# A change to a kernel

A Trainium2 kernel in raw Bass. Each change is traced through the code before it is run; then its result is given, and at the end why.

## The inputs

From the reference program:

~~~python
D_MODEL = 2048
BATCH = 1
SEQ = 256
DEPTH = 1
N_META = 16
BLOCK_Q = 128
D_MIX = D_MODEL
D_ATTN = D_MIX // 2
D_CONV = D_MIX - D_ATTN
ATTN_HEAD_DIM = 128
N_ATTN_HEADS = D_ATTN // ATTN_HEAD_DIM
CONV_GROUP_DIM = 128
N_CONV_GROUPS = D_CONV // CONV_GROUP_DIM
GROUP_DIM = 128
N_GROUPS = D_MIX // GROUP_DIM
CONV_WIDTH = 3
D_FF = -(-8 * D_MODEL // (3 * 256)) * 256
D_IN = 3 * D_ATTN + 3 * D_CONV + N_ATTN_HEADS
EPS = 1e-6
NEG = -1e30
HEAD_DIM = 128
ATTN_WIDTH = D_MODEL // 2
ATTN_HEADS = ATTN_WIDTH // HEAD_DIM
POOL_WIDTH = D_MODEL // 2
POOL_WINDOWS = (2, 4, 8, 16)
POOL_GROUPS = len(POOL_WINDOWS)
POOL_GROUP_WIDTH = POOL_WIDTH // POOL_GROUPS
DILATED_PATTERNS = ((128, 1), (512, 4), (2048, 16))
SUB_BLOCK = 128
D_FF_2 = 4 * D_MODEL
ROPE_THETA = 10000.0
LN_EPS = 1e-5
DEEPNORM_ALPHA = (2.0 * DEPTH) ** 0.25
DEEPNORM_BETA = (8.0 * DEPTH) ** -0.25
IN_WIDTH = 3 * ATTN_WIDTH + POOL_WIDTH + 2 * D_MODEL
_drawn_inputs = setup_inputs
def setup_inputs(seed=0):
    out = dict(first_inputs(seed))
    for name, value in second_inputs(seed + 1).items():
        if name != "x":
            out[name + "_2"] = value
    return out
def setup_inputs(seed=0):
    import zlib
    import numpy as np
    out = dict(_drawn_inputs(seed))
    spreads = {}
    factors = {'out_gain': 3.715,
     'norm_ffn': 5.068,
     'final_norm': 2.877,
     'pool_scale_2': 4.137,
     'ln_mix_b_2': 2.691,
     'ln_ff_b_2': 2.769}
    for name, (base, spread) in spreads.items():
        noise = np.random.default_rng([zlib.crc32(name.encode()), seed]).standard_normal(out[name].shape)
        drawn = base * np.exp(spread * noise) if base else spread * noise
        out[name] = __import__('jax').numpy.asarray(drawn.astype(out[name].dtype))
    for name, factor in factors.items():
        out[name] = (out[name] * factor).astype(out[name].dtype)
    return out
~~~

## The kernel

This version passes the check below. Parts that the changes do not touch are left out, as marked.

~~~python
from contextlib import ExitStack
import numpy as np
import concourse.bass as bass
from concourse import mybir
F32 = mybir.dt.float32
F32R = mybir.dt.float32r
I32 = mybir.dt.int32
ALU = mybir.AluOpType
ACT = mybir.ActivationFunctionType
AX_X = mybir.AxisListType.X
P = 128
D = 2048
KT = D // P
SEQ = 256
META = 16
TOK = META + SEQ
HEADS = 8
D_FF1 = 5632
D_FF2 = 8192
NEG = -1e30
RMS_EPS = 1e-6
LN_EPS = 1e-5
ALPHA = 2.0 ** 0.25
SCALE = float(P) ** -0.5
UNIT_K = 2
# ... lines 26 to 32 stand in the diff
GROUPS1 = (12, 12, 12, 8)
GROUPS2 = (16, 16, 16, 16)
KEYS1 = (META + P, TOK)
KEYS2 = (P, SEQ)
PARAMS = {}
_at = 0
for _name, _n in (("norm_mix", KT), ("out_gain", KT), ("norm_ffn", KT), ("final_norm", KT),
                  ("conv_w", 24), ("pool_scale", 8), ("ln_mix_g", KT), ("ln_mix_b", KT),
                  ("ln_ff_g", KT), ("ln_ff_b", KT), ("b_f", 1)):
# ... lines 42 to 44 left out
C_IDENT, C_FREQ, C_SIGN, C_RAMP = 0, P, P + 1, P + 2
# ... lines 46 to 49 left out
class Engine:
    def __init__(self, sem):
        self.sem, self.count, self.steps = sem, 0, []
    def do(self, make, *waits):
        self.count += 1
        self.steps.append((waits, make, self.sem, 1))
        return Ticket(self.sem, self.count)
    def quiet(self, make, *waits):
        self.steps.append((waits, make, None, 0))
    def load(self, make, sem, value, *waits):
        self.steps.append((waits, make, sem, 16))
        return Ticket(sem, value)
    def wait(self, *waits):
        self.steps.append((waits, None, None, 0))
    def now(self):
        return Ticket(self.sem, self.count)
    def play(self, eng):
        reached = {}
        for waits, make, sem, by in self.steps:
            for t in waits:
                if t is not None and t.value > reached.get(id(t.sem), 0):
# ... lines 71 to 78 left out
        self.ap, self.free, self.held, self.age = ap, (), False, 0
    def release(self, *tickets):
        self.free, self.held = tickets, False
class Ring:
    def __init__(self, aps):
        self.slots, self.turn = [Slot(a) for a in aps], 0
    def lend(self, aps, *free):
        lent = [Slot(a) for a in aps]
        for s in lent:
            s.free = free
        self.slots += lent
        return lent
    def take_back(self, lent):
        assert not any(s.held for s in lent)
        self.slots = [s for s in self.slots if s not in lent]
        return [t for s in lent for t in s.free]
    def take(self):
        free = [s for s in self.slots if not s.held]
        assert free, "no slot is free"
        s = min(free, key=lambda x: x.age)
        self.turn += 1
        s.age, s.held = self.turn, True
        return s
def two_blocks(nc, w, tokens, params, consts, mask1, mask2, positions, out):
    with ExitStack() as ctx:
# ... lines 104 to 107 left out
        h = sb("h", [P, KT, TOK])
        a_op = sb("a_op", [P, KT, 2, TOK], F32R)
        b_op = sb("b_op", [P, KT, 2, SEQ], F32R)
# ... lines 111 to 113 left out
        q = sb("q", [P, HEADS, SEQ])
        k = sb("k", [P, HEADS, TOK])
        v = sb("v", [P, 3, HEADS * P])
        ytile = sb("ytile", [P, KT, SEQ])
        probs = sb("probs", [P, 2, SEQ + TOK])
        probs_t = sb("probs_t", [P, 2 * SEQ])
        probs_t2 = sb("probs_t2", [META, P])
# ... lines 121 to 124 left out
        row = sb("row", [P, TOK])
# ... lines 126 to 128 left out
        acc = sb("acc", [P, TOK])
        acc2 = sb("acc2", [P, SEQ])
        csum = turn_tab[0:HEADS, 0:TOK]
        cneg = masks[0:HEADS, sum(KEYS1):sum(KEYS1) + TOK]
        cq = sb("cq", [P, 2, HEADS])
        gms = sb("gms", [P, KT, 2])
        work = Ring([sb(f"work{i}", [P, TOK])[:, :] for i in range(8)])
        tiny = Ring([sb(f"tiny{i}", [P, 6, 16])[:, :, :] for i in range(4)])
# ... lines 137 to 144 stand in the diff
        s_h = [sem(f"tokens_landed{i}") for i in range(KT // 2)]
        s_par, s_con, s_mask = sem("params_landed"), sem("consts_landed"), sem("masks_landed")
        s_pos, s_out = sem("positions_landed"), sem("outputs_stored")
        ident = con[:, C_IDENT:C_IDENT + P]
        def p_col(name, i):
            c = PARAMS[name] + i
            return par[:, c:c + 1]
        clock, asked = [0], [0]
        later_work = []
        def later(n, fn):
            asked[0] += 1
            later_work.append((clock[0] + n, asked[0], fn))
# ... lines 157 to 162 left out
        def staged(steps, gap=1):
            if next(steps, None) is not None:
                later(gap, lambda: staged(steps, gap))
        def need(book, key):
            while book.get(key) is None:
# ... lines 168 to 179 left out
        stream("w_in", KT, [0])
        order.extend(("w_f", 0, u, True) for u in range(2))
        stream("w_in", KT, range(1, 12))
        stream("w_out", KT, range(4))
        base = 0
        for n in GROUPS1:
            stream("w_gu", KT, range(base // 2, (base + n) // 2))
# ... lines 187 to 189 left out
        stream("w_in_2", KT, range(10))
        order.extend(("w_pool", 0, u, False) for u in range(2))
        stream("w_in_2", KT, range(10, 12))
# ... lines 193 to 195 left out
        stream("w_in_2", KT, range(12, 16))
# ... lines 197 to 199 left out
        stream("w_out_2", KT, range(4))
        base = 0
        for n in GROUPS2:
            stream("w_ff1", KT, range(base // 4, (base + n) // 4))
# ... lines 204 to 211 left out
        after = dict(zip(split_of, split_of[SPLIT - 1:]))
        loaded, landed, hi_done, lo_done = 0, {}, {}, {}
# ... lines 214 to 222 left out
        def raw_done(n, *readers):
            raw_free[n % RAW] = readers
            raw_read.add(n)
            load_units()
        def split_hi(n):
            if n is not None and n not in hi_done:
                i, j = n % RAW, place[n]
                hi_done[n] = act.do(lambda e: e.copy(w_hi[:, j, :], raw[:, i, :]), landed[n], *split_free[j])
        def split_lo(n):
            if n is not None and n not in lo_done:
                split_hi(n)
                i, j = n % RAW, place[n]
                lo_done[n] = dve.do(lambda e: e.tensor_tensor(
                    w_lo[:, j, :], raw[:, i, :], w_hi[:, j, :].bitcast(F32), ALU.subtract), hi_done[n])
                raw_done(n, hi_done[n], lo_done[n])
        unit_at = [0]
        def product(n_units, kt_of, moving, ready, tiles, width=P * BLOCK):
            per_unit = UNIT // width
            n_tiles = width // P
            banks = [None] * n_tiles
            for n in range(n_units):
                unit = unit_at[0]
                split_lo(unit)
                ahead = after.get(unit)
                j, last = place[unit], n == n_units - 1
                for t in range(n_tiles):
# ... lines 249 to 252 left out
                    cols, finish = tiles[t]
                    n_col = cols.stop - cols.start
                    if n == 0:
                        banks[t] = out_banks.take()
                    bank = banks[t]
                    for i in range(per_unit):
                        start, stop = n == 0 and i == 0, last and i == per_unit - 1
                        kt = kt_of(n, i)
# ... lines 261 to 267 stand in the diff
                                mm.reverse()
                        else:
                            mm = [(bank.ap[:, 0:n_col], wh, a_hi), (bank.ap[:, 0:n_col], wh, a_lo),
                                  (bank.ap[:, 0:n_col], wl, a_hi)]
                        for x, (o, s, m) in enumerate(mm):
                            tail = x == len(mm) - 1
                            def make(e, o=o, s=s, m=m, a=start and x == 0, z=stop and tail):
                                return e.matmul(o, s, m, start=a, stop=z, skip_group_check=True)
                            if tail and (stop or (t == n_tiles - 1 and i == per_unit - 1)):
                                done = pe.do(make, *waits)
                            else:
                                pe.quiet(make, *waits)
                    if last:
                        staged(finish(bank, done))
# ... lines 282 to 284 left out
        def from_a(kt, cols):
            return (a_op[:, kt, 0, cols], a_op[:, kt, 1, cols], a_op[:, kt, :, cols])
        def from_b(kt, cols):
            return (b_op[:, kt, 0, :], b_op[:, kt, 1, :], b_op[:, kt, :, :])
        REAL, ALL, CONV = slice(META, TOK), slice(0, TOK), slice(META - 2, TOK)
        def joined(bank, done):
            s = work.take()
            y = s.ap[:, 0:SEQ]
            t = act.do(lambda e: e.copy(y, bank.ap[:, SEQ:2 * SEQ]), done, *s.free)
            t = dve.do(lambda e: e.tensor_tensor(y, y, bank.ap[:, 0:SEQ], ALU.add), t)
            bank.release(t)
            return s, y, t
        def split_to(dst_hi, dst_lo, src, scale, *waits):
            if scale is None:
                t = act.do(lambda e: e.copy(dst_hi, src), *waits)
                return dve.do(lambda e: e.tensor_tensor(dst_lo, src, dst_hi.bitcast(F32), ALU.subtract), t)
            t = act.do(lambda e: e.activation(dst_hi, src, ACT.Copy, scale=scale), *waits)
            return dve.do(lambda e: e.scalar_tensor_tensor(
                dst_lo, src, scale, dst_hi.bitcast(F32), ALU.mult, ALU.subtract), t)
        def sums_to_rows(bank, col, src, starts, *waits):
            for n, s in enumerate(starts):
                t = pe.do(lambda e, n=n, s=s: e.matmul(bank.ap[:, col + n:col + n + 1], src[:, s:s + P],
                                                       ones[:, 0:1], start=True, stop=True),
                          *waits, *bank.free)
            return t
        def rsqrt(ms, y, scratch, *waits):
            t = dve.do(lambda e: e.reciprocal(scratch, ms), *waits)
            t = act.do(lambda e: e.activation(y, scratch, ACT.Sqrt), t)
            t = dve.do(lambda e: e.tensor_tensor(scratch, y, y, ALU.mult), t)
            t = dve.do(lambda e: e.tensor_tensor(scratch, scratch, ms, ALU.mult), t)
            t = dve.do(lambda e: e.tensor_scalar(scratch, scratch, -0.5, 1.5, ALU.mult, ALU.add), t)
            return dve.do(lambda e: e.tensor_tensor(y, y, scratch, ALU.mult), t)
        def rows_to_bank(bank, cols, starts, at, *waits):
            for col, s in zip(cols, starts):
                d = work.take()
                dg = d.ap[:, 0:P]
                t = dve.do(lambda e, col=col, dg=dg: e.tensor_scalar(dg, ident, col, None, ALU.mult),
                           *waits, *d.free)
                t = pe.do(lambda e, dg=dg, s=s: e.matmul(bank.ap[:, at + s:at + s + P], ones[:, :], dg,
# ... lines 324 to 330 stand in the diff
            ms, y, z = ty.ap[:, 0, 0:n], ty.ap[:, 1, 0:n], ty.ap[:, 2, 0:n]
            t = dve.do(lambda e: e.tensor_scalar(ms, bank.ap[:, 0:n], 1.0 / D, RMS_EPS, ALU.mult, ALU.add),
# ... lines 333 to 345 stand in the diff
            if first:
                acc_ready[0] = act.do(lambda e: e.activation(dst, src, ACT.Square), *waits, pe.now(), pool.now())
                return
            s = work.take()
            t = act.do(lambda e: e.activation(s.ap[:, 0:n], src, ACT.Square), *waits, *s.free)
            acc_ready[0] = pool.do(lambda e: e.tensor_tensor(dst, dst, s.ap[:, 0:n], ALU.add),
                                   t, acc_ready[0])
            s.release(acc_ready[0])
        got_h = []
        def load_h(i):
            got_h.append(sp.load(lambda e: e.dma_start(h[:, 2 * i:2 * i + 2, :], tokens[:, 2 * i:2 * i + 2, :]),
# ... lines 357 to 365 left out
        for i in range(3, KT // 2):
            load_h(i)
        got_con = sp.load(lambda e: e.dma_start(con[:, :], consts), s_con, 16)
        got_mask = sp.load(lambda e: e.dma_start(masks[:, 0:sum(KEYS1)], mask1), s_mask, 16)
        made_ones = pool.do(lambda e: e.memset(ones[:, :], 1.0))
        cleared = pool.do(lambda e: e.memset(probs[:, :, :], 0.0))
        a_ready = {}
        def first_operand(kt):
            a_ready[kt] = split_to(a_op[:, kt, 0, :], a_op[:, kt, 1, :], h[:, kt, :], p_col("norm_mix", kt),
                                   got_h[kt // 2], got_par)
        def first_square(kt):
            add_square(h[:, kt, :], kt == 0, acc[:, :], got_h[kt // 2])
        split_lo(0)
        first_operand(0)
        first_operand(1)
        split_lo(1)
        first_operand(2)
        first_operand(3)
        split_lo(2)
        for kt in range(4, KT):
# ... lines 386 to 395 stand in the diff
            def finish(bank, done):
                while row_ready[0] is None:
                    step()
                k_ready[hd] = dve.do(lambda e: e.tensor_tensor(k[:, hd, :], bank.ap[:, 0:TOK], row[:, :], ALU.mult),
                                     done, row_ready[0])
                bank.release(k_ready[hd])
                yield
            return ALL, finish
        def finish_q(hd):
            def finish(bank, done):
                s, y, t = joined(bank, done)
                yield True
                q_ready[hd] = dve.do(lambda e: e.scalar_tensor_tensor(
                    q[:, hd, :], y, SCALE, row[:, REAL], ALU.mult, ALU.mult), t, row_ready[0])
                s.release(q_ready[hd])
            return REAL, finish
        def to_v(hd, src_slot, src, t, n_full, rest):
            bank = side_banks.take()
            for n in range(n_full):
                t2 = pe.do(lambda e, n=n: e.transpose(bank.ap[:, n * P:(n + 1) * P], src[:, n * P:(n + 1) * P], ident),
                           t, got_con, *bank.free)
            if rest:
                t2 = pe.do(lambda e: e.transpose(bank.ap[0:rest, n_full * P:(n_full + 1) * P],
                                                 src[:, n_full * P:n_full * P + rest], ident))
            src_slot.release(t2)
            f = act.do(lambda e: e.copy(v[:, 0:n_full, hd * P:(hd + 1) * P],
                                        bank.ap[:, 0:n_full * P].rearrange("p (n d) -> p n d", d=P)), t2)
            if rest:
                f = act.do(lambda e: e.copy(v[0:rest, n_full, hd * P:(hd + 1) * P],
                                            bank.ap[0:rest, n_full * P:(n_full + 1) * P]), t2)
            bank.release(f)
            v_ready[hd] = f
        def finish_v(hd):
            def finish(bank, done):
                s = work.take()
                t = dve.do(lambda e: e.tensor_tensor(s.ap, bank.ap[:, 0:TOK], row[:, :], ALU.mult),
                           done, row_ready[0], *s.free)
# ... lines 433 to 435 left out
                to_v(hd, s, s.ap, t, 2, META)
            return ALL, finish
        c_ready = [None]
        H8 = slice(0, HEADS)
        def finish_f(bank, done):
            s1, s2, s3 = work.take(), work.take(), work.take()
            z, e1, m = s1.ap[H8, :], s2.ap[H8, :], s3.ap[H8, :]
            bf = par[H8, PARAMS["b_f"]:PARAMS["b_f"] + 1]
            t = dve.do(lambda e: e.tensor_tensor(z, bank.ap[H8, 0:TOK], row[H8, :], ALU.mult),
                       done, row_ready[0], *s1.free)
            bank.release(t)
            t = dve.do(lambda e: e.tensor_scalar(z, z, bf, None, ALU.add), t)
# ... lines 448 to 452 left out
            t2 = dve.do(lambda e: e.memset(m, 1.0), *s3.free)
            t = dve.do(lambda e: e.tensor_tensor_scan(csum, m, z, 0.0, ALU.mult, ALU.add), t, t2)
# ... lines 455 to 458 left out
            def turn():
# ... lines 460 to 471 left out
        product(2, lambda n, i: 8 * n + i, from_a, a_of, [(ALL, finish_f)], width=P)
# ... lines 473 to 478 left out
        def softmax(slot, spans, t, counts, *more):
            ty = tiny.take()
            mx, l, r = ty.ap[:, 0, 0:2], ty.ap[:, 1, 0:2], ty.ap[:, 2, 0:2]
            for i, (a, n) in enumerate(spans):
                t = dve.do(lambda e, i=i, a=a, n=n: e.reduce_max(mx[:, i:i + 1], slot.ap[:, a:a + n], AX_X), t, *ty.free)
# ... lines 484 to 498 left out
            ty.release(t)
            return t
        y_ready, ms_ready = {}, {}
        def group_square(g):
            s = work.take()
            y = s.ap[:, 0:SEQ]
            t = act.do(lambda e: e.activation(y, ytile[:, g, :], ACT.Square), y_ready[g], *s.free)
            def sums():
                b = side_banks.take()
                t2 = sums_to_rows(b, 0, s.ap, (0, P), t)
                s.release(t2)
                ms_ready[g] = dve.do(lambda e: e.tensor_scalar(gms[:, g, :], b.ap[:, 0:2], 1.0 / P, RMS_EPS,
                                                               ALU.mult, ALU.add), t2)
                b.release(ms_ready[g])
            later(3, sums)
        probs_t_free = [()]
        q_cols = (0, KEYS1[0])
        def head1(hd):
            state = {}
            def scores():
                b, s = side_banks.take(), prob_ring.take()
                sel = con[H8, hd:hd + 1].to_broadcast([HEADS, P])
                for i in range(2):
                    n, o = KEYS1[i], q_cols[i]
                    pe.quiet(lambda e, i=i, n=n, o=o: e.matmul(
                        b.ap[:, o:o + n], q[:, hd, i * P:(i + 1) * P], k[:, hd, 0:n], start=True, stop=False),
                        q_ready[hd], k_ready[hd], *b.free)
                    t = pe.do(lambda e, n=n, o=o: e.matmul(b.ap[:, o:o + n], sel, cneg[:, 0:n],
                                                           start=False, stop=True), c_ready[0])
                spans = ((0, KEYS1[0]), (SEQ, KEYS1[1]))
                for i, (a, n) in enumerate(spans):
                    o = q_cols[i]
                    t = dve.do(lambda e, i=i, a=a, n=n, o=o: e.scalar_tensor_tensor(
                        s.ap[:, a:a + n], b.ap[:, o:o + n], cq[:, i, hd:hd + 1], masks[:, o:o + n],
                        ALU.add, ALU.add), t, c_ready[0], got_mask, cleared, *s.free)
                b.release(t)
# ... lines 535 to 559 stand in the diff
                                             stop=True, skip_group_check=True))
                probs_t_free[0] = (t,)
                y_ready[hd] = act.do(lambda e: e.copy(ytile[:, hd, :], bo.ap[:, 0:SEQ]), t)
# ... lines 563 to 570 stand in the diff
            n = 2 * len(groups)
            ms = gms[:, groups[0]:groups[-1] + 1, :].rearrange("p g i -> p (g i)")
            y, z = ty.ap[:, 1, 0:n], ty.ap[:, 2, 0:n]
            t = rsqrt(ms, y, z, *[ms_ready[g] for g in groups], *ty.free)
            def one(x, g):
                b = side_banks.take()
                t2 = rows_to_bank(b, [ty.ap[:, 1, 2 * x + i:2 * x + i + 1] for i in range(2)], (0, P), 0, t)
                if x == len(groups) - 1:
                    ty.release(dve.now())
                later(1, lambda: scaled_group(g, b, t2))
            def scaled_group(g, b, t2):
                s = work.take()
                yn = s.ap[:, 0:SEQ]
                t3 = dve.do(lambda e: e.tensor_tensor(yn, ytile[:, g, :], b.ap[:, 0:SEQ], ALU.mult), t2, *s.free)
                b.release(t3)
                b_ready[g] = split_to(b_op[:, g, 0, :], b_op[:, g, 1, :], yn, p_col("out_gain", g), t3, *waits)
                s.release(b_ready[g])
            for x, g in enumerate(groups):
# ... lines 589 to 595 stand in the diff
                s = work.take()
                y = s.ap[:, 0:CONV_TOK]
                t = dve.do(lambda e: e.tensor_tensor(y, bank.ap[:, 0:CONV_TOK], row[:, CONV], ALU.mult), done, *s.free)
                bank.release(t)
                if what == "gate_c":
                    conv["gc", j] = (s, y, t)
                    return
                yield True
# ... lines 604 to 608 left out
                o = work.take()
                u = o.ap[:, 0:SEQ]
                t = dve.do(lambda e: e.tensor_scalar(u, y[:, 0:SEQ], p_col("conv_w", j), None, ALU.mult), t, *o.free)
                for tap in (1, 2):
                    t = dve.do(lambda e, tap=tap: e.scalar_tensor_tensor(
                        u, y[:, tap:tap + SEQ], p_col("conv_w", 8 * tap + j), u, ALU.mult, ALU.add), t)
                s.release(t)
                conv["u", j] = (o, u, t)
            def finish_b(bank, done):
                s, y, t = joined(bank, done)
                yield True
                t = pool.do(lambda e: e.tensor_tensor(y, y, row[:, REAL], ALU.mult), t)
# ... lines 621 to 624 left out
                g = HEADS + j
# ... lines 626 to 629 left out
                if j in (3, 7):
                    later(5, lambda: normed_groups(list(range(g - 3, g + 1))))
# ... lines 632 to 636 left out
        def into_h(j, bank, done, first_scale=None):
            hr = h[:, j, REAL]
            old = (h_ready[j],) if j in h_ready else ()
            if first_scale is None:
                t = dve.do(lambda e: e.tensor_tensor(hr, hr, bank.ap[:, 0:SEQ], ALU.add), done, *old)
            else:
                t = dve.do(lambda e: e.scalar_tensor_tensor(hr, hr, first_scale, bank.ap[:, 0:SEQ],
                                                            ALU.mult, ALU.add), done, *old)
            t = dve.do(lambda e: e.tensor_tensor(hr, hr, bank.ap[:, SEQ:2 * SEQ], ALU.add), t)
            bank.release(t)
            h_ready[j] = t
            return t
        def finish_norm_tile(j, gain, waits_a):
            def run(bank, done):
                t = into_h(j, bank, done)
                yield True
                a_ready[j] = split_to(a_op[:, j, 0, REAL], a_op[:, j, 1, REAL], h[:, j, REAL],
                                      p_col(gain, j), t, waits_a)
# ... lines 655 to 678 stand in the diff
            a_ready[kt] = None
        row_ready[0] = None
        for b in range(4):
            product(U, kt_plain, from_b, b_of, [finish_norm_tile(4 * b + i, "norm_ffn", a_free) for i in range(4)])
        def finish_gate_up(slot, what, keep, b_free):
            def finish(bank, done):
                s, y, t = joined(bank, done)
                yield True
                while row_ready[0] is None:
                    step()
                t = dve.do(lambda e: e.tensor_tensor(y, y, row[:, REAL], ALU.mult), t, row_ready[0])
# ... lines 690 to 702 left out
        def angles():
            s1, s2, s3 = work.take(), work.take(), work.take()
            ang, n, r = (s.ap[:, 0:SEQ] for s in (s1, s2, s3))
            freq, sign = con[:, C_FREQ:C_FREQ + 1], con[:, C_SIGN:C_SIGN + 1]
            got = sp.load(lambda e: e.dma_start(n.bitcast(I32), positions), s_pos, 16, *s2.free)
            for _ in range(12):
                yield True
            t = dve.do(lambda e: e.tensor_copy(ang, n.bitcast(I32)), got, *s1.free)
# ... lines 711 to 717 left out
            for c in (part1, part2, part3):
                t = dve.do(lambda e, c=c: e.scalar_tensor_tensor(ang, n, -c, ang, ALU.mult, ALU.add), t)
# ... lines 720 to 722 left out
            ts = act.do(lambda e: e.activation(sinr, ang, ACT.Sin), t, pe.now())
# ... lines 724 to 726 left out
            t = dve.do(lambda e: e.tensor_scalar(ang, ang, -1.0, float(np.pi / 2), ALU.mult, ALU.add), t)
# ... lines 728 to 733 left out
        later(40, lambda: staged(angles()))
        def scaled_angles():
            while row_ready[0] is None:
                step()
            t1, t2 = turned["angles"]
            dve.do(lambda e: e.tensor_tensor(cosr, cosr, row[:, REAL], ALU.mult), t1, t2, row_ready[0])
            return dve.do(lambda e: e.tensor_tensor(sinr, sinr, row[:, REAL], ALU.mult))
        keep = {}
        base = 0
        for gi, n in enumerate(GROUPS1):
# ... lines 744 to 751 left out
            def finish_down(j):
                def add(bank, done):
# ... lines 754 to 766 left out
        def finish_rope(dst, hd, book):
            def finish(bank, done):
# ... lines 769 to 775 left out
                t2 = act.do(lambda e: e.copy(w_[64:128, :], y[0:64, :]))
                yield True
                t3 = dve.do(lambda e: e.tensor_tensor(y, y, cosr, ALU.mult), t2, rope_ready[0])
                t2 = pool.do(lambda e: e.tensor_tensor(w_, w_, sinr, ALU.mult), t2, rope_ready[0])
# ... lines 780 to 784 left out
        def finish_v2(hd):
            def finish(bank, done):
                s, y, t = joined(bank, done)
                yield True
                t = dve.do(lambda e: e.tensor_tensor(y, y, row[:, REAL], ALU.mult), t, row_ready[0])
# ... lines 790 to 797 left out
        def residual(j):
            t = dve.do(lambda e: e.scalar_tensor_tensor(h[:, j, REAL], h[:, j, REAL], p_col("final_norm", j),
                                                        row[:, REAL], ALU.mult, ALU.mult),
                       row_ready[0], h_ready[j], a_ready[j], act.now())
            h_ready[j] = t
        for j in range(KT):
            later(1 + 2 * j, lambda j=j: residual(j))
# ... lines 805 to 807 left out
        def head2(hd):
            state = {}
            cols = (0, KEYS2[0])
            spans = ((0, KEYS2[0]), (KEYS2[0], KEYS2[1]))
            def scores():
                b, s = side_banks.take(), prob_ring.take()
# ... lines 814 to 818 left out
                t = dve.do(lambda e: e.scalar_tensor_tensor(s.ap[:, 0:P + SEQ], b.ap[:, 0:P + SEQ], SCALE,
                                                            masks[:, 0:P + SEQ], ALU.mult, ALU.add),
# ... lines 821 to 823 left out
                state.update(s=s, t=softmax(s, spans, t, counts))
            def turn():
                s, t = state["s"], state["t"]
                bt = side_banks.take()
                for x, a in enumerate((0, P, 2 * P)):
                    t2 = pe.do(lambda e, a=a: e.transpose(bt.ap[:, a:a + P], s.ap[:, a:a + P], ident), t, *bt.free)
                s.release(t2)
                f = act.do(lambda e: e.copy(probs_t[:, 0:3 * P], bt.ap[:, 0:3 * P]), t2, *probs_t_free[0])
                bt.release(f)
                state["t"] = f
            def values():
                bo = side_banks.take()
                hs = slice(hd * P, (hd + 1) * P)
                pe.quiet(lambda e: e.matmul(bo.ap[:, 0:SEQ], v[:, 0, hs], probs_t[:, 0:SEQ], start=True, stop=False,
                                            skip_group_check=True), state["t"], v_ready[hd], *bo.free)
                t = pe.do(lambda e: e.matmul(bo.ap[:, P:SEQ], v[:, 1, hs], probs_t[:, SEQ:3 * P], start=False,
                                             stop=True, skip_group_check=True))
                probs_t_free[0] = (t,)
                s = work.take()
                y = s.ap[:, 0:SEQ]
                f = act.do(lambda e: e.copy(y, bo.ap[:, 0:SEQ]), t, *s.free)
                bo.release(f)
# ... lines 846 to 853 stand in the diff
        pool_ready = {}
        def finish_u(j):
            g = j // 2
            win = POOL_WINDOWS[g]
            def finish(bank, done):
                s, y, t = joined(bank, done)
                yield True
                x = work.take()
                tz = pool.do(lambda e: e.memset(x.ap[:, 0:META], 0.0), *x.free)
                t = dve.do(lambda e: e.tensor_tensor(x.ap[:, REAL], y, row[:, REAL], ALU.mult), t, *x.free)
                s.release(t)
                src, lo, span, t = x, 0, 1, (t, tz)
                while span < win:
                    lo += span
                    o = work.take()
                    t = (pool.do(lambda e, o=o, src=src, lo=lo, span=span: e.tensor_tensor(
                        o.ap[:, lo:TOK], src.ap[:, lo:TOK], src.ap[:, lo - span:TOK - span], ALU.add), *t, *o.free),)
# ... lines 871 to 875 left out
                dst = ytile[:, 8 + j, :]
                ramp = con[:, C_RAMP + 16 * g:C_RAMP + 16 * (g + 1)]
                t1 = dve.do(lambda e: e.scalar_tensor_tensor(dst, src.ap[:, REAL], 1.0 / win, x.ap[:, REAL],
                                                             ALU.mult, ALU.subtract), *t)
                t2 = dve.do(lambda e: e.tensor_tensor(src.ap[:, META:2 * META], src.ap[:, META:2 * META], ramp, ALU.mult), t1)
                pool_ready[j] = dve.do(lambda e: e.tensor_tensor(dst[:, 0:META], src.ap[:, META:2 * META],
                                                                 x.ap[:, META:2 * META], ALU.subtract), t2)
# ... lines 883 to 888 left out
        def finish_gate(slot, *waits):
            def finish(bank, done):
                s, y, t = joined(bank, done)
                yield True
                t = dve.do(lambda e: e.tensor_tensor(y, y, row[:, REAL], ALU.mult), t)
                yield True
                sig_ready[slot] = act.do(lambda e: e.activation(ytile[:, slot, :], y, ACT.Sigmoid), t, *waits)
# ... lines 896 to 901 left out
        for half in range(2):
            n = n0 + half
            for g in (2 * half, 2 * half + 1):
                for m in range(2):
                    bank = out_banks.take()
                    for kt in range(2):
                        at = (g % 2) * 512 + kt * 256 + m * P
                        t = pe.do(lambda e, n=n, at=at, g=g, kt=kt, bank=bank: e.matmul(
                            bank.ap[:, 0:SEQ], raw[:, n % RAW, at:at + P], ytile[:, 8 + 2 * g + kt, :],
                            start=(kt == 0), stop=(kt == 1)), landed[n], pool_ready[2 * g + kt], *bank.free)
                    j = 2 * g + m
                    s = work.take()
                    y = s.ap[:, 0:SEQ]
                    f = act.do(lambda e, y=y, bank=bank: e.copy(y, bank.ap[:, 0:SEQ]), t, *s.free)
# ... lines 916 to 926 left out
        def branches(b, base, to_a):
# ... lines 928 to 935 left out
            def pooled_(i):
                j = 4 * b + i
                def finish(bank, done):
# ... lines 939 to 943 left out
                    if to_a is None:
                        merged_ready[j] = pool.do(lambda e: e.tensor_tensor(q[:, j, :], y, ytile[:, base + i, :], ALU.add),
# ... lines 946 to 948 left out
                    t = pool.do(lambda e: e.tensor_tensor(y, y, ytile[:, base + i, :], ALU.add), t, sig_ready[base + i])
# ... lines 950 to 959 left out
        for x in range(4):
            base = (0, 4, 8, 12)[x]
            product(U, kt_plain, from_a, a_of, [finish_gate(base + i, pool.now(), dve.now()) for i in range(4)])
        a_free = pe.now()
        flush()
        for j in range(KT):
# ... lines 966 to 968 left out
        for j in range(8):
            later(1 + j, lambda j=j: late_split(j))
# ... lines 971 to 973 left out
        HALF = KT // 2
        shift_ready = [None]
        sum_ready = [None, None]
        def centre(j, first):
            hr = h[:, j, REAL]
            t = dve.do(lambda e: e.tensor_tensor(hr, hr, shift[:, :], ALU.subtract), h_ready[j], shift_ready[0],
                       pool.now())
            h_ready[j] = t
            if first:
                sum_ready[0] = dve.do(lambda e: e.tensor_copy(acc[:, REAL], hr), t, pool.now(), pe.now())
                sum_ready[1] = act.do(lambda e: e.activation(acc2[:, :], hr, ACT.Square), t, pe.now(), pool.now())
                return
            s = work.take()
            t2 = act.do(lambda e: e.activation(s.ap[:, 0:SEQ], hr, ACT.Square), t, *s.free)
            adder = dve if j == KT - 1 else pool
            sum_ready[0] = adder.do(lambda e: e.tensor_tensor(acc[:, REAL], acc[:, REAL], hr, ALU.add), t, sum_ready[0])
            sum_ready[1] = adder.do(lambda e: e.tensor_tensor(acc2[:, :], acc2[:, :], s.ap[:, 0:SEQ], ALU.add),
                                   t2, sum_ready[1])
            s.release(sum_ready[1])
        def norm_tile(j):
            if j < HALF:
                hr = h[:, j, REAL]
                if j == 0:
                    sum_ready[0] = dve.do(lambda e: e.tensor_copy(acc[:, REAL], hr), h_ready[j], pool.now(), pe.now())
                else:
                    sum_ready[0] = pool.do(lambda e: e.tensor_tensor(acc[:, REAL], acc[:, REAL], hr, ALU.add),
                                           h_ready[j], sum_ready[0])
                if j == HALF - 1:
                    def mean():
                        b = side_banks.take()
                        t = pe.do(lambda e: e.matmul(b.ap[:, 0:SEQ], ones[:, :], acc[:, REAL], start=True, stop=True),
                                  sum_ready[0], *b.free)
# ... lines 1006 to 1019 stand in the diff
            means = ty.ap[:, 5, 0:4]
            warm = act.do(lambda e: e.activation(ty.ap[:, 1, 0:1], ones[:, 0:1], ACT.Sqrt), *ty.free)
            t = sums_to_rows(bank, 0, acc, (META, META + P), sum_ready[0])
            t = sums_to_rows(bank, 2, acc2, (0, P), sum_ready[1])
            t = dve.do(lambda e: e.tensor_scalar(means, bank.ap[:, 0:4], 1.0 / D, None, ALU.mult), t, *ty.free)
            bank.release(t)
            d = means[:, 0:2]
            t = dve.do(lambda e: e.tensor_tensor(z, d, d, ALU.mult), t)
            t = dve.do(lambda e: e.scalar_tensor_tensor(m2, means[:, 2:4], LN_EPS, z, ALU.add, ALU.subtract), t)
            t = rsqrt(m2, y, z, t, warm)
            t = dve.do(lambda e: e.scalar_tensor_tensor(o, d, -1.0, y, ALU.mult, ALU.mult), t)
            rows = side_banks.take()
            rows_to_bank(rows, [ty.ap[:, 1, i:i + 1] for i in range(2)], (0, P), 0, t)
            t = rows_to_bank(rows, [ty.ap[:, 3, i:i + 1] for i in range(2)], (0, P), SEQ, t)
            ty.release(dve.now())
            return rows, t
        def normed_tile(j, gain, bias, rows, ready):
            hr = h[:, j, REAL]
            t = dve.do(lambda e: e.tensor_tensor(hr, hr, rows.ap[:, 0:SEQ], ALU.mult), h_ready[j], ready, *sum_ready)
            t = dve.do(lambda e: e.tensor_tensor(hr, hr, rows.ap[:, SEQ:2 * SEQ], ALU.add), t)
            h_ready[j] = act.do(lambda e: e.activation(hr, hr, ACT.Identity, scale=p_col(gain, j), bias=p_col(bias, j)), t)
            if j == KT - 1:
                rows.release(t)
# ... lines 1043 to 1051 left out
        a_free = pe.now()
        flush()
        rows, ready = norm_rows()
        for j in range(KT):
            a_ready[j] = None
        def normed_pair(j):
            his = []
            for x in (j, j + 1):
                t = normed_tile(x, "ln_mix_g", "ln_mix_b", rows, ready)
                his.append(act.do(lambda e, x=x: e.copy(a_op[:, x, 0, REAL], h[:, x, REAL]), t, a_free))
# ... lines 1062 to 1066 left out
        for j in range(4, KT, 2):
            later(2 * j - 6, lambda j=j: normed_pair(j))
# ... lines 1069 to 1096 left out
        rows, ready = norm_rows()
# ... lines 1098 to 1112 left out
def pack_weight(m, tiles=None):
    rows, cols = m.shape
# ... lines 1115 to 1122 left out
def shape_constants():
# ... lines 1124 to 1131 left out
    rows = np.arange(P)[:, None]
# ... lines 1133 to 1142 left out
def kernel(**inputs):
# ... lines 1144 to 1203 left out
    got = r.results[0]["out"]
    return np.ascontiguousarray(got.transpose(2, 1, 0)).reshape(1, SEQ, D)
~~~

## The check

Each version is built for the chip and then run in the instruction-level simulator with its race detector on. The run must end, and the outputs must be finite and agree with the reference within bounds. A version can fail by a data race, a semaphore race, a deadlock, NaN or inf, wrong values, a read of memory that it has not written, or a refusal by the build. The simulator fills memory that was never written with NaN and refuses most reads of bytes that still belong to an earlier tile.

## Change 1, to the kernel above

~~~diff
--- before.py
+++ after.py
@@ -26,7 +26,7 @@
 BLOCK = 4
 UNIT = UNIT_K * BLOCK * P
 RAW = 5
-HEAD_STEPS = 14
+HEAD_STEPS = 16
 SPLIT = 4
 CONV_TOK = SEQ + 2
 POOL_WINDOWS = (2, 4, 8, 16)
@@ -137,8 +137,8 @@
         prob_ring = Ring([probs[:, i, :] for i in range(2)])
         def psum(name):
             return ctx.enter_context(nc.psum_tensor(name, [P, 512], F32))
-        out_banks = Ring([psum(f"out_bank{i}")[:, :] for i in range(5)])
-        side_banks = Ring([psum(f"side_bank{i}")[:, :] for i in range(3)])
+        out_banks = Ring([psum(f"out_bank{i}")[:, :] for i in range(6)])
+        side_banks = Ring([psum(f"side_bank{i}")[:, :] for i in range(2)])
         sp = Engine(None)
         pe, act, dve, pool = (Engine(sem(f"{n}_done")) for n in ("pe", "act", "dve", "pool"))
         s_raw = [sem(f"raw_landed{i}") for i in range(RAW)]
@@ -261,7 +261,7 @@
                         a_hi, a_lo, a_both = moving(kt, cols)
                         at = i * width + t * P
                         wh, wl = w_hi[:, j, at:at + P], w_lo[:, j, at:at + P]
-                        waits = [hi_done[unit], lo_done[unit], *ready(kt)] + (list(bank.free) if start else [])
+                        waits = [lo_done[unit], *ready(kt)] + (list(bank.free) if start else [])
                         if n_col == SEQ:
                             mm = [(bank.ap[:, 0:2 * SEQ], wh, a_both), (bank.ap[:, 0:SEQ], wl, a_hi)]
                             if not start:
@@ -324,7 +324,8 @@
                                                          start=True, stop=True), t, *bank.free)
                 d.release(t)
             return t
-        def rms_rows(dst, starts, *waits):
+        row_ready = [None]
+        def rms_rows(at, starts, *waits):
             bank, ty = side_banks.take(), tiny.take()
             n = len(starts)
             t = sums_to_rows(bank, 0, acc, starts, *waits)
@@ -333,13 +334,13 @@
                        t, *ty.free)
             bank.release(t)
             t = rsqrt(ms, y, z, t)
-            b2 = side_banks.take()
-            t = rows_to_bank(b2, [ty.ap[:, 1, i:i + 1] for i in range(n)], starts, 0, t)
+            yield True
+            spread = side_banks.take()
+            t = rows_to_bank(spread, [ty.ap[:, 1, i:i + 1] for i in range(n)], [s - at for s in starts], 0, t)
             ty.release(dve.now())
-            width = starts[-1] + P
-            t = act.do(lambda e: e.copy(dst[:, 0:width], b2.ap[:, 0:width]), t, dve.now(), pool.now())
-            b2.release(t)
-            return t
+            row_ready[0] = act.do(lambda e: e.copy(row[:, at:TOK], spread.ap[:, 0:TOK - at]),
+                                  t, dve.now(), pool.now())
+            spread.release(row_ready[0])
         acc_ready = [None]
         def add_square(src, first, dst, *waits):
             n = src.shape[-1]
@@ -386,10 +387,7 @@
             later(2 * kt - 7, lambda kt=kt: first_operand(kt))
         for kt in range(KT):
             later(2 * kt, lambda kt=kt: first_square(kt))
-        row_ready = [None]
-        def first_row():
-            row_ready[0] = rms_rows(row, (0, P, TOK - P), acc_ready[0], made_ones, got_con)
-        later(2 * KT + 1, first_row)
+        later(2 * KT + 3, lambda: staged(rms_rows(0, (0, P, TOK - P), acc_ready[0], made_ones, got_con), 6))
         a_of = lambda kt: need(a_ready, kt)
         q_ready, k_ready, v_ready = {}, {}, {}
         def finish_k(hd):
@@ -535,25 +533,28 @@
                 state.update(s=s, t=softmax(s, spans, t, None))
             def turn():
                 s, t = state["s"], state["t"]
-                bt, bo = side_banks.take(), side_banks.take()
+                got = []
                 for kt in range(2):
+                    b = side_banks.take()
                     for i in range(2):
-                        o = kt * SEQ + i * P
-                        pe.quiet(lambda e, i=i, kt=kt, o=o: e.transpose(
-                            bt.ap[:, o:o + P], s.ap[:, i * SEQ + kt * P:i * SEQ + (kt + 1) * P], ident),
-                            t, *bt.free)
-                t2 = pe.do(lambda e: e.transpose(bo.ap[0:META, SEQ:SEQ + P], s.ap[:, 2 * SEQ:2 * SEQ + META], ident),
-                           *bo.free)
+                        t2 = pe.do(lambda e, i=i, kt=kt, b=b: e.transpose(
+                            b.ap[:, i * P:(i + 1) * P], s.ap[:, i * SEQ + kt * P:i * SEQ + (kt + 1) * P], ident),
+                            t, *b.free)
+                    if kt == 0:
+                        t2 = pe.do(lambda e, b=b: e.transpose(b.ap[0:META, SEQ:SEQ + P],
+                                                              s.ap[:, 2 * SEQ:2 * SEQ + META], ident))
+                        got.append(dve.do(lambda e, b=b: e.tensor_copy(probs_t2[:, :], b.ap[0:META, SEQ:SEQ + P]),
+                                          t2, *probs_t_free[0]))
+                    got.append(act.do(lambda e, b=b, kt=kt: e.copy(probs_t[:, kt * SEQ:(kt + 1) * SEQ],
+                                                                   b.ap[:, 0:SEQ]), t2, *probs_t_free[0]))
+                    b.release(*got)
                 s.release(t2)
-                f = act.do(lambda e: e.copy(probs_t[:, :], bt.ap[:, :]), t2, *probs_t_free[0])
-                g = dve.do(lambda e: e.tensor_copy(probs_t2[:, :], bo.ap[0:META, SEQ:SEQ + P]), t2, *probs_t_free[0])
-                bt.release(f)
-                state.update(bo=bo, t=(f, g))
+                state["t"] = got
             def values():
-                bo = state["bo"]
+                bo = side_banks.take()
                 hs = slice(hd * P, (hd + 1) * P)
                 pe.quiet(lambda e: e.matmul(bo.ap[:, 0:SEQ], v[:, 0, hs], probs_t[:, 0:SEQ], start=True, stop=False,
-                                            skip_group_check=True), *state["t"], v_ready[hd])
+                                            skip_group_check=True), *state["t"], v_ready[hd], *bo.free)
                 pe.quiet(lambda e: e.matmul(bo.ap[:, P:SEQ], v[0:META, 2, hs], probs_t2[:, :], start=False,
                                             stop=False, skip_group_check=True))
                 t = pe.do(lambda e: e.matmul(bo.ap[:, 0:SEQ], v[:, 1, hs], probs_t[:, SEQ:2 * SEQ], start=False,
@@ -563,8 +564,8 @@
                 bo.release(y_ready[hd])
                 group_square(hd)
             later(HEAD_STEPS * hd + 1, scores)
-            later(HEAD_STEPS * hd + 12, turn)
-            later(HEAD_STEPS * hd + 18, values)
+            later(HEAD_STEPS * hd + 15, turn)
+            later(HEAD_STEPS * hd + 24, values)
         b_ready = {}
         def normed_groups(groups, *waits):
             ty = tiny.take()
@@ -589,7 +590,7 @@
                 later(3 + 2 * x, lambda x=x, g=g: one(x, g))
         for hd in range(HEADS):
             head1(hd)
-        later(HEAD_STEPS * HEADS + 20, lambda: normed_groups(list(range(HEADS))))
+        later(HEAD_STEPS * HEADS + 22, lambda: normed_groups(list(range(HEADS))))
         conv = {}
         def finish_conv(j, what):
             def finish_edge(bank, done):
@@ -655,24 +656,8 @@
                 yield True
                 add_square(h[:, j, REAL], j == 0, acc[:, REAL], t)
                 if j == KT - 1:
-                    def rows():
-                        row_ready[0] = rms_rows_real(acc_ready[0])
-                    later(2, rows)
+                    later(10, lambda: staged(rms_rows(META, (META, META + P), acc_ready[0]), 8))
             return REAL, run
-        def rms_rows_real(*waits):
-            bank, ty = side_banks.take(), tiny.take()
-            t = sums_to_rows(bank, 0, acc, (META, META + P), *waits)
-            ms, y, z = ty.ap[:, 0, 0:2], ty.ap[:, 1, 0:2], ty.ap[:, 2, 0:2]
-            t = dve.do(lambda e: e.tensor_scalar(ms, bank.ap[:, 0:2], 1.0 / D, RMS_EPS, ALU.mult, ALU.add),
-                       t, *ty.free)
-            bank.release(t)
-            t = rsqrt(ms, y, z, t)
-            b2 = side_banks.take()
-            t = rows_to_bank(b2, [ty.ap[:, 1, i:i + 1] for i in range(2)], (0, P), 0, t)
-            ty.release(dve.now())
-            t = act.do(lambda e: e.copy(row[:, REAL], b2.ap[:, 0:SEQ]), t, dve.now(), pool.now())
-            b2.release(t)
-            return t
         b_of = lambda kt: need(b_ready, kt)
         a_free = pe.now()
         for kt in range(KT):
@@ -846,8 +831,8 @@
                 b_ready[hd] = split_to(b_op[:, hd, 0, :], b_op[:, hd, 1, :], y, None, f, b_free)
                 s.release(b_ready[hd])
             later(HEAD_STEPS * hd + 1, scores)
-            later(HEAD_STEPS * hd + 12, turn)
-            later(HEAD_STEPS * hd + 18, values)
+            later(HEAD_STEPS * hd + 15, turn)
+            later(HEAD_STEPS * hd + 24, values)
         b_free = pe.now()
         for hd in range(HEADS):
             head2(hd)
@@ -1006,14 +991,13 @@
                         shift_ready[0] = act.do(lambda e: e.activation(shift[:, :], b.ap[:, 0:SEQ], ACT.Copy,
                                                                        scale=1.0 / (HALF * P)), t, dve.now(), pool.now())
                         b.release(shift_ready[0])
-                        centre(0, True)
-                    later(2, mean)
+                    later(10, mean)
+                    for x in range(HALF):
+                        later(15 + 2 * x, lambda x=x: centre(x, x == 0))
                 return
             while shift_ready[0] is None:
                 step()
             centre(j, False)
-            for x in {8: (1, 2), 9: (3, 4), 10: (5, 6), 11: (7,)}.get(j, ()):
-                centre(x, False)
         def norm_rows():
             bank, ty = side_banks.take(), tiny.take()
             d, y, z, o, m2 = (ty.ap[:, i, 0:2] for i in (0, 1, 2, 3, 4))
~~~

### Trace

1. Inventory, in diff order.
 - `HEAD_STEPS` goes from 14 to 16.
 - `out_banks` goes from 5 to 6 and `side_banks` from 3 to 2, so the PSUM total stays 8.
 - `product` drops `hi_done[unit]` from its waits.
 - `rms_rows` becomes a generator with argument `at`, writes `row[:, at:TOK]` and sets `row_ready[0]`, which is now declared earlier.
 - The first row is staged at 2*KT+3 with gap 6.
 - `turn` in `head1` takes one side bank per `kt`, and `values` takes its own bank.
 - Turn and values offsets become 15 and 24, in both head functions. The head normalisation moves from +20 to +22.
 - `rms_rows_real` is removed. The real row is staged at 10 with gap 8.
 - `mean` moves to 10, and `centre(0..7)` to 15+2x.

2. Dropped wait: does PE still see `w_hi`? `lo_done[n]` comes from a DVE instruction that waits on `hi_done[n]` and reads `w_hi`. A DVE completion increment therefore follows the ACT completion. PE waits on `lo_done[unit]` before it reads either half. The chain ACT, DVE, PE closes it.

3. Generator semantics. `staged` calls `next`. The first call runs the sums, the `rsqrt` and `yield True`, so it reschedules. The second runs the broadcast and the copy, then ends with the default None. The arguments are evaluated when the lambda fires. At clock 35 the last `first_square` (clock 30) has been emitted, so `acc_ready[0]` is the final one.
 - Shapes, first row: starts 0, 128, 144 with `at=0`, width 272, which equals `TOK`.
 - Shapes, real row: starts 16, 144 become 0, 128, and `spread.ap[:, 0:256]` goes to `row[:, 16:272]`. This matches the removed code.
 - The copy waits for `t`, `dve.now()` and `pool.now()`, taken at emission of the copy, so earlier row readers on those engines are covered.

4. Can a reader see `row` before it is written? The first row arrives at clock 41, possibly after the first K product ends. `finish_k` loops `while row_ready[0] is None: step()`. `finish_f`, `finish_q` and `finish_v` lack the loop. If the first K tiles come first, as the stream order `[0]` then `w_f` suggests, they are held behind it. The assignment of block 0 is in left-out lines. The real row lands 18 steps after the last norm tile, and `finish_gate_up` and `scaled_angles` both loop. `residual` is scheduled after the rope code, and the rope products last far longer than 18 steps. No printed line calls `rms_rows_real` now, and the left-out part of `finish_down` cannot be read.

5. Side banks: does a ring of two run out? `scores`, `sums`, `mean` and both `rms_rows` halves release within one call. `turn` takes `b` and releases it inside each `kt` trip, and `values` takes and releases `bo` itself. `one` holds a bank for one step until `scaled_group`, and successive calls are 2 steps apart, so one is held at a time per group list. Head normalisation starts at 16*8+22=150, giving `one` at 153 to 167. At about 32 steps per conv product (the step call is left out), `normed_groups` for j=3 falls near clock 105 and for j=7 after 192. The lists do not overlap, so one bank stays free. `norm_rows` frees its sums bank before the long-held `rows`.

6. Head schedule, hd 0, 3, 7. Scores run at 1, 49, 113; turn at 15, 63, 127; values at 24, 72, 136. The next `turn` after hd 0 is at 31, after values at 24, so `probs_t_free[0]` names the right reader. A probability slot is held from 1 to 15 and the next is taken at 17, within the ring of two.

7. `turn` data flow. For kt=0, transposes go to columns 0:128 and 128:256, then `b.ap[0:META, SEQ:SEQ+P]` follows in PE order. `t2` is the last of the three, and matmuls complete in program order. The kt=1 transposes also carry `*b.free`. `b.release(*got)` includes both the DVE and the ACT ticket for kt=0, so no later PE write overtakes either copy. `s.release(t2)` uses the last transpose. `values` waits on all of `got`, on `v_ready`, and now on `*bo.free`. `probs_t` columns 0:256 and 256:512 are both written.

8. Does the kt=0 pair meet in PSUM? `dve.do(... e.tensor_copy(probs_t2[:, :], b.ap[0:META, SEQ:SEQ+P]), t2, ...)` and `act.do(... b.ap[:, 0:SEQ] ...)` wait on the same `t2`, not on each other. They read disjoint columns of one bank, both in partitions 0 to 15. Before the change the sources were two banks, `bo` and `bt`. The Trainium skill's PSUM page says ScalarE and VectorE reads in one bank and quadrant collide on silicon, reads against reads included. This is a real hazard on hardware. Both accesses are reads of disjoint bytes, so they form no ordinary data race. Whether the simulator's detector flags a read pair is not shown by the printed lines. This stays open.

9. `centre` order: could `centre(8, False)` add into `acc` before `centre(0, True)` overwrites it? `norm_tile(7)` at clock c puts `mean` at c+10, `centre(0)` at c+15 and `centre(7)` at c+29. `norm_tile(8)` comes at the last unit of the next product, about 28 or 29 steps later with 8 units of 4 tiles. `centre(0, True)` is thus first, and later additions chain on `sum_ready` in any order. `shift_ready` is set at c+10, before 15. `centre(0)` waits for `pe.now()` before it overwrites `acc`, which `mean` reads. After tile 15, `flush()` precedes `norm_rows()`, so no centring is missed.

10. Neighbours. `centre` takes and releases its work slot in one call, so bunching costs no slots. `ty` in `rms_rows` is held for 6 or 8 steps out of four tiny slots. New tickets refer only to already emitted instructions, so no cyclic wait arises. The bank total of 8 is legal, and no GpSimd instruction reads PSUM.

11. Weighing. Waits, shapes, bank rotation and accumulation order close in the printed lines. The riskiest new access is the ACT read of `b.ap[:, 0:SEQ]` beside the DVE read of the same bank. Its bytes are protected from overwrite by `b.release(*got)`, but no line orders the two reads. If the check treats a read pair as a bank conflict, the failure would be B, first met in head 0. Since they are reads of disjoint bytes, the forecast leans to a pass, with that reservation.

Verdict before the run: it passes the check (chance of passing: 62 in 100).

### Result

The version failed with a data race.

~~~text
PsumBankConflict: PSUM bank conflict (core 0): Activation READ(side_bank0) and the earlier DVE READ(side_bank0) both use PSUM bank 6, partitions 0-31, and nothing orders them: the earlier instruction is DVE instruction #130 and engine Activation is only synchronized with DVE instructions through #126.
Prior Instruction I-22355 : DVE TensorCopy wait:S[pe_done]>=108 out=[dt.float32@probs_t2_set:[[128, 16], [1, 128]]] in=[dt.float32@side_bank0_set+256:[[512, 16], [1, 128]]]  update:S[dve_done]++1
Current Instruction I-18169 : ACT TensorCopy wait:S[pe_done]>=108 out=[dt.float32@probs_t_set:[[512, 128], [1, 256]]] in=[dt.float32@side_bank0_set:[[512, 128], [1, 256]]]  update:S[act_done]++1
~~~

## Trying a fix

Step 8 found this. In `turn` at `kt == 0`, DVE #130 copies into `probs_t2` and ACT copies into `probs_t`; both read `side_bank0` after `pe_done` 108, while ACT knows DVE only through #126. ACT must wait on the DVE ticket, which `got` already holds.

~~~diff
--- before.py
+++ after.py
@@ -547,5 +547,5 @@
                                           t2, *probs_t_free[0]))
                     got.append(act.do(lambda e, b=b, kt=kt: e.copy(probs_t[:, kt * SEQ:(kt + 1) * SEQ],
-                                                                   b.ap[:, 0:SEQ]), t2, *probs_t_free[0]))
+                                                                   b.ap[:, 0:SEQ]), t2, *got, *probs_t_free[0]))
                     b.release(*got)
                 s.release(t2)
~~~

At `kt == 0`, `got` holds only the DVE copy when the ACT arguments are evaluated, so the two reads of the bank are ordered. At `kt == 1` it adds only tickets of copies emitted earlier, so no cycle arises. No bank, slot or byte count changes. The other printed bank readers are chained or on one engine. What remains is a fault later in the run, such as the delayed rows or `centre`, that this early stop hid. Chance of passing: 87 in 100.

The patched version passed the check.

The pass confirms that `*got` orders the ACT copy behind the DVE copy, and that no other fault the check detects was hidden behind this one; the patched version was not run on a chip. The patch cures the fault and keeps the whole change, but gives up any overlap of the two copies at `kt == 0`. At `kt == 1` it also names the earlier ACT copy's ticket, order that the cure does not need. The opposite order, with the ACT copy first and the DVE copy waiting on its ticket, or both copies on one engine, would also keep two engines from reading the bank at once.

## Why change 1 failed

The deciding rule is on the Trainium skill's PSUM page: two engines in one bank and 32-partition quadrant collide, reads against reads and disjoint columns included. Before the change, separate banks, `bo` and `bt`, kept the two copies apart with no wait between them.

On a chip. Where the two reads overlap in time, the page reports `PSUM_COLLISION`, status 1004, and mostly wrong data for the colliding readers.

The trace in hindsight. Step 8 found the exact pair and cited the rule, then left it open because "Whether the simulator's detector flags a read pair is not shown by the printed lines". Step 11 then leaned to a pass "Since they are reads of disjoint bytes". The PSUM page rejects that ground expressly, and two copies with the same `t2` and no mutual ticket broke its rule before any run.

The clock figures of steps 5 and 9 rest on an estimated number of steps per product; no run shows them wrong, since the patched version keeps those schedules and passes. Step 7's claim about `b.release(*got)` holds, but it protects the bank against the next PE write, not the two readers against each other.

To carry over. When a change lets more than one engine touch a PSUM bank, list every access to that bank and require that any two by different engines in the same 32-partition quadrant are ordered, by a wait or a chain of waits, even for two reads of disjoint columns.
